# A change to a kernel

A Trainium2 kernel in raw Bass. Each change is traced through the code before it is run; then its result is given, and at the end why.

## The inputs

From the reference program:

~~~python
D_MODEL = 1024
BATCH = 1
SEQ = 512
DEPTH = 1
CTX_LEN = 256
GRID_W = 64
D_MIX = D_MODEL
D_CONV = D_MIX // 2
D_RWKV = D_MIX - D_CONV
RWKV_HEAD = 64
RWKV_HEADS = D_RWKV // RWKV_HEAD
W_LORA = 64
A_LORA = 64
G_LORA = 128
N_DIR = 2
D_FF = ((8 * D_MODEL // 3 + 127) // 128) * 128
PROJ = 3 * D_CONV + 3 * D_RWKV + W_LORA + A_LORA + G_LORA
RMS_EPS = 1e-6
GN_EPS = 64e-5
DECAY_SCALE = math.exp(-0.5)
MIX_WIDTH = D_MODEL
HG_HEADS = 4
HG_DK = 128
HG_DV = 128
HG_KEY_WIDTH = HG_HEADS * HG_DK
HG_VAL_WIDTH = HG_HEADS * HG_DV
HG_CHUNK = 64
ATT_HEADS = 8
ATT_KV_HEADS = 2
ATT_GROUP = ATT_HEADS // ATT_KV_HEADS
ATT_HD = 64
ATT_Q_WIDTH = ATT_HEADS * ATT_HD
ATT_KV_WIDTH = ATT_KV_HEADS * ATT_HD
WINDOW = 128
ATT_BLOCK = 128
HG_COLS = 2 * HG_KEY_WIDTH + 2 * HG_VAL_WIDTH
ATT_COLS = ATT_Q_WIDTH + 2 * ATT_KV_WIDTH
IN_COLS = HG_COLS + ATT_COLS
D_FF_2 = 2816
CONV_W = 3
EPS = 1e-6
_drawn_inputs = setup_inputs
def setup_inputs(seed=0):
    out = dict(first_inputs(seed))
    for name, value in second_inputs(seed + 1).items():
        if name != "x":
            out[name + "_2"] = value
    return out
def setup_inputs(seed=0):
    import zlib
    import numpy as np
    out = dict(_drawn_inputs(seed))
    spreads = {}
    factors = {'ctx': 3.706,
     'c_ctx': 8.0,
     'rw_w_up': 3.573,
     'rw_k_k': 8.0,
     'rw_k_a': 5.677,
     'rw_ln_g': 3.886,
     'rw_ln_b': 8.0,
     'ffn_conv_b': 8.0,
     'b_attn_2': 3.978,
     'hg_norm_w_2': 5.973,
     'sinks_2': 8.0,
     'norm_ffn_w_2': 3.902,
     'conv_b_2': 5.795,
     'final_norm_w_2': 2.865}
    for name, (base, spread) in spreads.items():
        noise = np.random.default_rng([zlib.crc32(name.encode()), seed]).standard_normal(out[name].shape)
        drawn = base * np.exp(spread * noise) if base else spread * noise
        out[name] = __import__('jax').numpy.asarray(drawn.astype(out[name].dtype))
    for name, factor in factors.items():
        out[name] = (out[name] * factor).astype(out[name].dtype)
    return out
~~~

## The kernel

This version passes the check below. Parts that the changes do not touch are left out, as marked.

~~~python
from contextlib import ExitStack
import numpy as np
import concourse.bass as bass
from concourse import mybir
F32 = mybir.dt.float32
F32R = mybir.dt.float32r
U32 = mybir.dt.uint32
ALU = mybir.AluOpType
ACT = mybir.ActivationFunctionType
AX = mybir.AxisListType
P = 128
D = 1024
KB = D // P
TX = 512
TC = 256
TT = TC + TX
# ... lines 17 to 21 left out
DECAY = float(np.exp(-0.5))
EPS = 1e-6
GN_EPS = 64e-5
HD = 64
L = 64
NJ = 4
NCC, NCX = TC // L, TX // L
NC = NCC + NCX
# ... lines 30 to 56 left out
def constants():
# ... lines 58 to 61 left out
    def both(a):
# ... lines 63 to 70 left out
    for d in range(2):
        late = 1 - d
# ... lines 73 to 79 left out
        before, upto = (t < s, t <= s) if d == 0 else (t > s, t >= s)
# ... lines 81 to 139 left out
def two_blocks(nc, xT, ctxT, vec, con, band, w8, w11, lora, gup, outT):
    with ExitStack() as ctx:
# ... lines 142 to 147 left out
        banks = [ctx.enter_context(nc.psum_tensor(f"bank{b}", [P, 512], F32)) for b in range(8)]
# ... lines 149 to 189 left out
        w_out = pieces("w_out", 0, at_kk)
# ... lines 191 to 200 left out
        class Area:
            def __init__(self, at=0, of=None):
                self.at, self.of = at, arena if of is None else of
            def take(self, *shape):
                n = int(np.prod(shape))
                a = self.of[:, self.at:self.at + n]
                self.at += n
                assert self.at <= NARENA, self.at
                names = " ".join(f"d{i}" for i in range(len(shape)))
                return a.rearrange(f"p ({names}) -> p {names}",
                                   **{f"d{i}": n for i, n in enumerate(shape)}) if len(shape) > 1 else a
        def vcol(name, *shape):
            o, w = VEC[name]
            a = v[:, o:o + w]
            if not shape:
                return a
            names = " ".join(f"d{i}" for i in range(len(shape)))
            return a.rearrange(f"p ({names}) -> p {names}", **{f"d{i}": n for i, n in enumerate(shape)})
# ... lines 219 to 225 left out
        def spread(a, *shape):
            return a.unsqueeze(len(a.shape)).broadcast_to([P, *shape])
        ident, ones, headones = kcol("ident"), kcol("ones"), kcol("headones")
# ... lines 229 to 241 left out
        kk = A1.take(4, TT)
        y_conv, rT, g_lo = px[:, 0:4], px[:, 12:16], px[:, 16]
        y_sum, bonus = px[:, 4:8], px[:, 8:12]
        kv_row = arena[:, 0:9 * TT]
        kT, vT, lowT = kv[:, 0:4], kv[:, 4:8], kv[:, 8]
# ... lines 247 to 253 left out
        acc_x = Area(staged + KB * TX).take(TX)
        NSUM = 5
        mod1 = mod[:, 0:2 * KB, :].rearrange("p (e k) c -> p e k c", e=2)
        ada_row = Area(2 * KB * P).take(4, 4 * P)
        gates = Area(staged).take(2, 2, NC, NJ, L)
# ... lines 259 to 266 stand in the diff
        v_x = xa.take(NCX, 2, NJ, L)
        v_c = px[:, 4:8].rearrange("p c (e j t) -> p c e j t", e=2, j=NJ)
        stat = rstd_c[:, 8:8 + 2 * NJ * (TT // P)].rearrange("p (b h) -> p b h", h=2 * NJ)
        AS, AV = Area(at_scan), Area(4 * TT)
        class Scan:
            def __init__(self):
                self.S = AS.take(2, NJ, HD)
                self.w6 = AS.take(NJ, L)
                self.Y1 = AS.take(NJ, L)
                self.pe = AS.take(NJ, L + 1)
# ... lines 277 to 282 stand in the diff
                self.X, self.Y = (AS.take(NJ, L) for _ in range(2))
# ... lines 284 to 294 stand in the diff
        assert AV.at <= 9 * TT
        A3 = Area(staged + 6144)
# ... lines 297 to 311 left out
        qh, kh, vv, g2, aq = (A5.take(4, TX) for _ in range(5))
# ... lines 313 to 316 left out
        cum = A5.take(4, TX)
# ... lines 318 to 358 left out
        class Steps:
            def __init__(self, eng, name):
                self.eng, self.sem, self.n, self.per, self.i = eng, s[name], 0, 0, 0
            def do(self, ins):
                ins.then_inc(self.sem, 1)
                self.n += 1
# ... lines 365 to 368 left out
            def end(self, turns):
# ... lines 370 to 376 left out
        def place(d, n):
            if n < NCC:
                return n * L if d == 0 else TC - L - n * L
            return TC + (n - NCC) * L if d == 0 else TT - L - (n - NCC) * L
# ... lines 381 to 384 left out
        HALVES = (slice(0, HD), slice(HD, P))
        def head(r):
            return r.start // HD
        def across(r):
            return HALVES[1 - head(r)]
        def values(d, n):
            c = place(d, n) // L
# ... lines 392 to 397 stand in the diff
        def four(b, at, w, of=None):
            return b[:, at:at + NJ * (of or w)].rearrange("p (j t) -> p j t", j=NJ)[:, :, 0:w]
# ... lines 400 to 408 left out
        def _(sp):
            def load(g, i, src, at, used):
                if used is not None:
                    sp.wait_ge(s[used[0]], used[1])
# ... lines 413 to 418 left out
                sp.dma_start(to, ap).then_inc(s[f"slot_in{g % 2}"], 16)
# ... lines 420 to 432 left out
            def load_paced(g, at, m, u):
                sp.wait_ge(s["product"], DONE[g - 2])
                to = ring[:, g % 2, :].rearrange("p (c n) -> p c n", c=2)
                for e in range(PARTS):
                    l = 3 + 2 * u + e // 2
                    sp.wait_ge(s[("nx_mm0", "dx_mm0")[e % 2]], 5 * m + l - 1)
                    c, half = e // 2, slice(KB * P // 2 * (e % 2), KB * P // 2 * (e % 2 + 1))
                    sp.dma_start(to[:, c, half], w8[2 * at + c][:, half]).then_inc(s[f"slot_in{g % 2}"], 16)
            sp.dma_start(v[:, :], vec).then_inc(s["vec_in"], 16)
# ... lines 442 to 445 left out
            sp.dma_start(k_[:, 0:NFIRST], con[:, 0:NFIRST]).then_inc(s["con_in"], 16)
            sp.dma_start(x[:, :, :], xT).then_inc(s["x_in"], 16)
            load_ada(0, 1)
            load(FIRST, 0, w8, 8, None)
            load_ada(1, KB)
            sp.dma_start(ctx_sb, ctxT).then_inc(s["ctx_in"], 16)
# ... lines 452 to 458 stand in the diff
            for u in range(2):
                load(g + u, 0, w8, 21 + u, FREED[g + u - 2])
# ... lines 461 to 464 left out
            sp.wait_ge(s["bh0"], 2 * NCC)
            sp.dma_start(gup_sb, gup).then_inc(s["gup_in"], 16)
# ... lines 467 to 469 left out
            for n, slot in enumerate((2, 3, 0, 1, 4, 5, 10, 8, 9, 6, 7)):
                g = SLOT["W_IN2"] + n
                load(g, 0, w8, 63 + slot, FREED[g - 2])
                if n == 3:
                    sp.dma_start(band_sb, band[:, 1, :]).then_inc(s["masks_in"], 16)
                    sp.dma_start(k_[:, AT_LEVEL:AT_LEVEL + NLEVEL], con[:, NCON:]).then_inc(s["masks_in"], 16)
# ... lines 476 to 478 left out
            for k in range(0, KB, 2):
                sp.wait_ge(s["normed"], 8 * KB + k + 2)
# ... lines 481 to 483 left out
        def _(pe):
            mm = nc.tensor.matmul
# ... lines 486 to 656 left out
            def done(name, d, count):
                if count > 0:
                    pe.wait_ge(s[f"{name}{d}"], count)
            def tiles(out, lhs, rhs):
                for j in range(NJ):
                    for r in HALVES:
# ... lines 663 to 683 stand in the diff
                for j in range(NJ):
                    at = (4 + j) * TT + L * c
                    last = nc.tensor.transpose(banks[6 + c % 2][:, P * j:P * j + P], kv_row[:, at:at + 2 * L], ident)
# ... lines 687 to 711 stand in the diff
                done("kt", d, q + 1)
                done("bh", d, 2 * q + 2)
                done("kh", d, 2 * q + 2)
                if isx:
                    done("rt", d, q - NCC + 1)
# ... lines 717 to 730 left out
            def turned(m, d):
                sc = scans[d]
                done("nk", d, 2 * m + 2)
                for j in range(NJ):
                    last = nc.tensor.transpose(bank[d][1][:, P * j:P * j + P], sc.bk[:, j].rearrange("p e t -> p (e t)"),
                                               ident)
                last.then_inc(s[f"tok_mm{d}"], 1)
            def state_in(n, d):
                sc = scans[d]
                done("nk", d, 2 * n + 2)
                done("S", d, n)
                v_in = values(d, n)
                for j in range(NJ):
                    out = bank[d][3][:, L * j:L * j + L]
                    for r in HALVES:
                        mm(out[across(r)], sc.ktrt[r, n % 3, j, 0:L], sc.S[r, n % 2, j, :], start=True, stop=False)
                    for e, r in enumerate(HALVES):
                        last = mm(out[across(r)], sc.nk[r, n % 2, e, j, 0:L], v_in[r, e, j, :], start=False, stop=True)
                last.then_inc(s[f"gu_mm{d}"], 1)
# ... lines 750 to 781 left out
            def nx(m, d, l):
                sc = scans[d]
                done("X", d, 5 * m + l - 1)
                if l == 2:
                    done("nk", d, 2 * m + 2)
                    done("Y", d, 5 * m)
                tiles(lambda j, r: bank[d][2][r, 32 * j:32 * j + 32], lambda j, r: sc.nk[r, m % 2, 1 - head(r), j, 0:L],
                      lambda j, r: side(sc.X[r, j, :], l, d)).then_inc(s[f"nx_mm{d}"], 1)
            def dx(m, d, l):
                sc = scans[d]
                done("w", d, 5 * m + l - 1)
                if l == 2:
                    done("Y1", d, m + 1)
                else:
                    done("Y", d, 5 * m + l - 2)
                turn = sc.Y1 if l == 2 else sc.Y
                if l < LEVELS:
                    last = tiles(lambda j, r: bank[d][2][r, 128 + 32 * j:160 + 32 * j], lambda j, r: turn[r, j, :],
                                 lambda j, r: sc.w[r, j, :])
                else:
                    last = tiles(lambda j, r: bank[d][2][r, 128 + 32 * j:160 + 32 * j], lambda j, r: sc.w6[r, j, :],
                                 lambda j, r: side(sc.Y[r, j, :], l, 1 - d))
                last.then_inc(s[f"dx_mm{d}"], 1)
            def gate_products(first, last):
                pe.wait_ge(s["g_sig"], 1)
# ... lines 807 to 822 left out
            both = (0, 1)
# ... lines 824 to 838 stand in the diff
                if n == NC - 1:
                    for d in both:
                        done("Y", d, 5 * NC)
                    gate_products(2, NJ)
# ... lines 843 to 848 stand in the diff
                    for d in both:
                        state_terms(n, d)
                if inv:
                    for d in both:
# ... lines 853 to 858 stand in the diff
                if ada:
                    ada_select(n)
                if n >= NCC:
                    for d in both:
                        results(n, d)
                if n == NC - 2:
                    gate_products(1, 2)
                if inv:
                    for d in both:
# ... lines 868 to 883 stand in the diff
                        dx(m, d, 6)
            for d in both:
                pe.wait_ge(s[f"y_out{d}"], NCX)
            for j in range(NJ):
                mm(y_means[j][:, :], headones, y_sum[:, j, :], start=True, stop=True).then_inc(s["y_mean"], 1)
# ... lines 889 to 1184 left out
        def _(se):
# ... lines 1186 to 1237 left out
            def split_normed(shift, to=hf_hi, src=hf):
                for k in range(KB):
                    se.wait_ge(s["h_f"], split_n[0] + k + 1)
                    bias = 0.0 if shift is None else shift[:, k:k + 1]
                    act_f(to[:, k, :], src[:, k, :], ACT.Copy if shift is None else ACT.Identity,
                          bias=bias).then_inc(s["h_hi"], 1)
# ... lines 1244 to 1268 left out
            def take(to, bank, product, **kw):
                se.wait_ge(s["product"], product)
                act_f(to, bank, ACT.Copy, **kw).then_inc(s["taken"], 1)
# ... lines 1272 to 1304 left out
            def key_squares(j):
                act_f(kk_sq[:, j, :], kT[:, j, :], ACT.Square, scale=vcol("kk")[:, j:j + 1]).then_inc(s["head_sq"], 1)
# ... lines 1307 to 1315 left out
            se.wait_ge(s["head_rec"], 1)
            act_f(stat_wide.rearrange("p b (h t) -> p b h t", t=HD), spread(stat, TT // P, 2 * NJ, HD), ACT.Sqrt).then_inc(s["head_root"], 1)
# ... lines 1318 to 1335 stand in the diff
            def update_in(n, d):
                done("gu_mm", d, 2 * n + 1)
                act_f(scans[d].gu, four(bank[d][3], 0, L), ACT.Copy, scale=-1.0).then_inc(s[f"gu{d}"], 1)
# ... lines 1339 to 1345 left out
            def state_padded(n, d):
# ... lines 1347 to 1349 left out
                for e, r in enumerate(HALVES):
                    act_f(state_pad[d][r, e], scans[d].S[r, n % 2], ACT.Copy).then_inc(s[f"Sp{d}"], 1)
            def decay_exps(q):
                for d, sc in enumerate(scans):
                    at, end = (1, L - 1) if d == 0 else (0, 0)
# ... lines 1355 to 1363 stand in the diff
            def tok_out(m, d):
                done("tok_mm", d, m + 1)
                done("ds_mm", d, m)
                act_f(scans[d].tok.rearrange("p j e t -> p (j e t)"), bank[d][1][:, :], ACT.Copy).then_inc(s[f"tok{d}"], 1)
            def first_result(n, d):
                done("y_mm", d, n - NCC + 1)
# ... lines 1370 to 1375 stand in the diff
                        ins = act_f(keys_made(d, q)[:, j, :], gates[:, d, 1, place(d, q) // L, j, :], ACT.Identity,
                                    scale=vcol("ka")[:, j:j + 1], bias=unka[:, j:j + 1])
                    ins.then_inc(s[f"kd{d}"], 1)
# ... lines 1379 to 1387 stand in the diff
                        update_in(n, d)
                    for d in range(2):
                        update_out(n, d)
# ... lines 1391 to 1402 stand in the diff
                if n == NC - 2:
                    for d in range(2):
                        done("kh", d, 2 * NC)
                        done("rt", d, NCX)
# ... lines 1407 to 1415 stand in the diff
                se.wait_ge(s["gate_bonus"], j + 1)
                act_f(gate_gain[:, j, :], gate_banks[j][:, :], ACT.Copy,
                      scale=vcol("lng")[:, j:j + 1]).then_inc(s["gate_gain"], 1)
            for d in range(2):
                se.wait_ge(s[f"y_mm{d}"], NCX)
# ... lines 1421 to 1433 left out
            def ffn(first, up, down, taken, name):
# ... lines 1435 to 1438 left out
                def first_tap(i, u):
# ... lines 1440 to 1443 left out
                    act_f(conv[u].rearrange("p (y x) -> p y x", y=GRID_H), pad[u][:, 0:GRID_H, 0:GRID_W], ACT.Identity,
                          scale=tap_w[u][:, 0:1], bias=tap_w[u][:, 9:10]).then_inc(s["first_tap"], 1)
# ... lines 1446 to 1481 left out
                def tile(i, m, last=False):
# ... lines 1483 to 1488 left out
                    if name == 1:
                        act_f(hf_b[:, mt, :], x[:, mt, :], ACT.Square,
                              scale=vcol("fin")[:, mt]).then_inc(s["squares"], 1)
# ... lines 1492 to 1504 left out
            def taken2(t):
                if t < 20:
                    high(w_in2[t % 2], SLOT["W_IN2"] + t // 2 + 1, KB, t % 2 * KB, p_in2 + t + 1, 0, 0)
                bank, bias = banks[t % 2][:, :], vcol("batt")
# ... lines 1509 to 1664 left out
        def _(pool):
# ... lines 1666 to 1673 left out
            for d, sc in enumerate(scans):
                nc.gpsimd.memset(sc.S, 0.0).then_inc(s["presets"], 1)
                nc.gpsimd.memset(sc.w6, 0.0).then_inc(s["presets"], 1)
                nc.gpsimd.memset(sc.pe[:, :, (L if d else 0):(L if d else 0) + 1], 1.0).then_inc(s["presets"], 1)
                nc.gpsimd.tensor_tensor(sc.Y1, ident[:, 0:L].unsqueeze(1).broadcast_to([P, NJ, L]),
                                        ident[:, L:P].unsqueeze(1).broadcast_to([P, NJ, L]),
                                        ALU.add).then_inc(s["presets"], 1)
            def done(name, d, count):
                if count > 0:
                    pool.wait_ge(s[f"{name}{d}"], count)
# ... lines 1684 to 1738 stand in the diff
                if q + 1 < NC:
# ... lines 1740 to 1743 left out
            def accumulate(pairs, base):
                n = len(pairs)
                for k in range(1, KB - 1):
                    pool.wait_ge(s["squares"], base + n * (k + 1))
                    for e, (acc, sq) in enumerate(pairs):
                        if k > 1:
                            steps.last(n - 1 if k < KB - 2 else n - 1 - e)
                        ins = nc.gpsimd.tensor_tensor(acc, sq[:, 0, :] if k == 1 else acc, sq[:, k, :], ALU.add)
# ... lines 1752 to 1777 left out
        def _(dve):
# ... lines 1779 to 1841 left out
            for k in range(1, NSUM):
# ... lines 1843 to 1845 left out
                ins = V.tensor_tensor(acc_x, h[:, 0, :] if k == 1 else acc_x, h[:, k, :], ALU.add)
# ... lines 1847 to 1925 left out
            for j in range(NJ):
                V.scalar_tensor_tensor(rkr[:, j, :], rT[:, j, :], vcol("rk")[:, j:j + 1], kT[:, j, TC:TT], ALU.mult,
                                       ALU.mult).then_inc(s["rkr"], 1)
# ... lines 1929 to 1931 left out
            steps.do(V.tensor_scalar(stat.rearrange("p b h -> p (b h)"), banks[7][:, 0:8 * (TT // P)], 1e-24, None,
                                     ALU.max))
            steps.last()
            V.reciprocal(stat.rearrange("p b h -> p (b h)"),
# ... lines 1936 to 1944 stand in the diff
                turned = banks[6 + c % 2][:, :].rearrange("p (j e t) -> p e j t", j=NJ, e=2)
                for e, r in enumerate(HALVES):
                    if 0 <= c + e < NC:
                        ins = V.tensor_copy((v_c[:, c + e] if c + e < NCC else v_x[:, c + e - NCC])[r, e], turned[r, e])
# ... lines 1949 to 1955 stand in the diff
                    dve.wait_ge(s[f"{name}{d}"], count)
# ... lines 1957 to 1959 left out
                return mask.unsqueeze(1).broadcast_to([P, NJ, mask.shape[-1]])
# ... lines 1961 to 1966 stand in the diff
                V.tensor_tensor_scan(to, reset, gate, 0.0, ALU.mult, ALU.add).then_inc(s[f"cum{d}"], 1)
            def w_out(m, d, l):
                sc = scans[d]
                done("nx_mm", d, 5 * m + l - 1)
                to = sc.w if l < LEVELS else sc.w6[:, :, 32 * d:32 * d + 32]
                V.tensor_tensor(to, four(bank[d][2], 0, 32), over(maskw[:, d, l - 2]), ALU.mult).then_inc(s[f"w{d}"], 1)
            def x_out(m, d, l):
# ... lines 1974 to 1976 left out
                early = sides(sc.X, l, d)
                V.tensor_tensor(early, add, early, ALU.add).then_inc(s[f"X{d}"], 1)
# ... lines 1979 to 1984 left out
            def y_last(m, d):
# ... lines 1986 to 1988 left out
                late = sc.Y[:, :, 32 * (1 - d):32 * (1 - d) + 32]
                V.tensor_tensor(late, four(bank[d][2], 128, 32), late, ALU.add).then_inc(s[f"Y{d}"], 1)
            def first_level(q, d):
                sc = scans[d]
                done("nk", d, 2 * q + 2)
                done("dx_mm", d, 5 * (q - 1) + 1)
                late = sc.Y1.rearrange("p j (b e) -> p j b e", e=2)[:, :, :, 1 - d]
                for e, r in enumerate(HALVES):
                    data = sc.nk[:, q % 2, 1 - e, :, 0:L].rearrange("p j (b e) -> p j b e", e=2)[:, :, :, 1 - d]
                    ins = V.copy_predicated(late[r], over(masky1[:, d]).bitcast(U32)[r], data[r])
                ins.then_inc(s[f"Y1{d}"], 1)
            def first_turned(q, d):
                sc = scans[d]
                done("Y1", d, q + 1)
                done("nx_mm", d, 5 * q)
                V.transpose(flat(sc.X), flat(sc.Y1)).then_inc(s[f"X{d}"], 1)
# ... lines 2005 to 2010 left out
            def state_out(n):
                for d, sc in enumerate(scans):
                    done("ds_mm", d, n + 1)
# ... lines 2014 to 2020 stand in the diff
                done("y_out", 1 - d, NC - n)
                at = place(d, n) - TC
# ... lines 2023 to 2034 stand in the diff
                m, q = n + 1, n + 2
                inv, prep, ada = 0 <= m < NC, q < NC, -1 <= n < 7
# ... lines 2037 to 2042 stand in the diff
                        x_turned(m, d, 2)
                if 0 <= n < NC - 1:
                    state_out(n)
                if inv:
# ... lines 2047 to 2052 left out
                if ada:
                    at = 16 + 4 * (n + 1)
# ... lines 2055 to 2063 stand in the diff
                    for j in range(NJ):
                        dve.wait_ge(s["gate_mm"], j + 1)
                        V.scalar_tensor_tensor(bonus[:, j, :], bonus[:, j, :], vcol("lnb")[:, j:j + 1], gate_banks[j][:, :],
# ... lines 2067 to 2073 left out
                if inv:
                    for d in both:
                        w_out(m, d, 4)
# ... lines 2077 to 2106 stand in the diff
                                       ALU.add).then_inc(s["y_centred"], 1)
            def y_gated(j):
# ... lines 2109 to 2118 left out
            for j in range(NJ):
# ... lines 2120 to 2126 left out
                V.tensor_tensor(y_rwkv[:, j, :], gate_gain[:, j, :], bonus[:, j, :], ALU.add).then_inc(s["mixed"], 1)
# ... lines 2128 to 2214 left out
            def taps_grid(i, u):
                to = conv[u].rearrange("p (y x) -> p y x", y=GRID_H)
                for n in range(1, 9):
                    if n > 1:
                        steps.last()
                    ins = V.scalar_tensor_tensor(to, pad[u][:, n // 3:n // 3 + GRID_H, n % 3:n % 3 + GRID_W],
# ... lines 2221 to 2224 left out
            def taps_causal(i, u):
# ... lines 2226 to 2228 left out
                for n in range(1, 3):
                    steps.last()
                    ins = V.scalar_tensor_tensor(conv[u], pad1[u][:, n:n + TX], v[:, bass.ds(f0 + n, 1)], conv[u],
# ... lines 2232 to 2263 left out
            def decay(l):
# ... lines 2265 to 2269 left out
                early, late = halves(flat2(cum), l)
# ... lines 2271 to 2274 left out
            def scale(l):
# ... lines 2276 to 2291 left out
            def states(first, last):
                for n in range(first, last):
# ... lines 2294 to 2297 left out
                    else:
                        dve.wait_ge(s["h_S"], n)
                        for hd in range(NH):
                            ins = V.scalar_tensor_tensor(S_in[n + 1][:, hd, :], S_in[n][:, hd, :],
# ... lines 2302 to 2452 left out
def _arrange(a):
# ... lines 2454 to 2467 left out
    w8 = np.concatenate([ada[:16], _tiles(w_in), ada[16:], _tiles(g["w_out"][0]), _tiles(up1),
                         _tiles(w_in2), _tiles(w_out2), _tiles(up2)])
    w11 = np.concatenate([_halves(g["ffn_w_down"][0]), _halves(g["w_down_2"][0])])
    lora = np.zeros((P, 2, 2, 4, P), np.float32)
# ... lines 2472 to 2521 left out
~~~

## The check

Each version is built for the chip and then run in the instruction-level simulator with its race detector on. The run must end, and the outputs must be finite and agree with the reference within bounds. A version can fail by a data race, a semaphore race, a deadlock, NaN or inf, wrong values, a read of memory that it has not written, or a refusal by the build. The simulator fills memory that was never written with NaN and refuses most reads of bytes that still belong to an earlier tile.

## Change 1, to the kernel above

~~~diff
--- before.py
+++ after.py
@@ -259,8 +259,6 @@
         at_scan = staged + 4 * NC * NJ * L
         kk_sq = Area(9 * TT + 4 * TX).take(NJ, TT)
         at_up = at_scan + 4 * KB * P
-        up = Area(at_up).take(2, 2, 4, P)
-        rkr = Area(at_up + 16 * P).take(4, TX)
         gup_sb = gates[:, 0, 1, 2:4].rearrange("p n j t -> p (n j t)")
         xa = Area(0, x[:, :, :].rearrange("p k t -> p (k t)"))
         stat_wide = Area(0, x[:, :, :].rearrange("p k t -> p (k t)")).take(TT // P, 2 * NJ * HD)
@@ -277,6 +275,7 @@
             def rest(self, d):
                 A = AS if d else AV
                 self.ktrt = A.take(3, NJ, 2 * L)
+                self.at_nk = A.at
                 self.nk = A.take(2, 2, NJ, 2 * L)
                 self.cum = [rstd[:, NJ * L * d:NJ * L * d + NJ * L].rearrange("p (j t) -> p j t", j=NJ), AS.take(NJ, L)]
                 self.bk = AS.take(NJ, 2, L)
@@ -284,11 +283,15 @@
                 self.gu = A.take(NJ, L)
                 self.w = AS.take(NJ, 32)
                 self.tok = AS.take(NJ, 2, L)
-                self.plast = AS.take(4, NJ)
+                self.plast = AS.take(3, NJ)
         scans = [Scan(), Scan()]
         assert AS.at <= at_up
         for d, sc in enumerate(scans):
             sc.rest(d)
+        at_up2 = scans[1].at_nk + 2 * NJ * 2 * L
+        up = Area(at_up2).take(2, 4, P)
+        rkr = Area(at_up2 - 4 * TX).take(4, TX)
+        assert at_up2 - 4 * TX >= at_up
         state_pad = [gates[:, d, 1, 0:2] for d in range(2)]
         unka = AS.take(NJ)
         ada_row2 = AS.take(4, P)
@@ -392,6 +395,8 @@
             return v_c[:, c] if c < NCC else v_x[:, c - NCC]
         def keys_made(d, q):
             return gates[:, d, 0, place(d, q - 1) // L] if q else scans[d].tok[:, 0:2].rearrange("p j e t -> p (j e) t")
+        TOKEN_GATE_BANKS = ((0, 1), (2, 3), (6, 7), (2, 3), (6, 7), (3, 7), (3, 7), (3, 7))
+        TOKEN_GATES_AFTER = (3, 4, 4, 4 + 2, 4 + 3, 4 + 5, 4 + 6, 4 + 7)
         def met(n):
             return NCC - 1 - n if n < NCC else 2 * NCC + NCX - 1 - n
         bank = [banks[0:4], banks[4:8]]
@@ -452,7 +457,9 @@
             load_stage("W_IN", w8, 8, 1)
             sp.dma_start(k_[:, NFIRST:NCON], con[:, NFIRST:NCON]).then_inc(s["con_in2"], 16)
             sp.wait_ge(s["product"], DONE[SLOT["W_IN"] - 1])
-            sp.dma_start(up.rearrange("p a b c d -> p (a b c d)"), lora).then_inc(s["lora_in"], 16)
+            for k, r in enumerate(HALVES):
+                sp.dma_start(up[r].rearrange("p d j t -> p d (j t)"),
+                             lora[r].rearrange("p (d k n) -> p d k n", d=2, k=2)[:, :, k]).then_inc(s["lora_in"], 16)
             load_stage("W_INB", w8, 16)
             load_stage("W_INC", w8, 17)
             g = SLOT["ADA2"]
@@ -663,21 +670,27 @@
                         last = mm(out(j, r), lhs(j, r), rhs(j, r), start=True, stop=True)
                 return last
             def kk_spread(j):
-                if j:
-                    pe.wait_ge(s["pre_out"], j)
+                if j > 1:
+                    pe.wait_ge(s["pre_out"], j - 1)
+                early, late = banks[7 - 2 * (j % 2)], banks[6 - 2 * (j % 2)]
                 for b in range(TT // P):
-                    out = banks[7][:, P * b:P * b + P] if b < 2 else banks[6][:, P * (b - 2):P * (b - 2) + P]
+                    out = early[:, P * b:P * b + P] if b < 2 else late[:, P * (b - 2):P * (b - 2) + P]
                     last = nc.tensor.transpose(out, stat_wide[:, b, P * j:P * j + P], ident)
                 last.then_inc(s["pre_mm"], 1)
-            def gate_terms(i):
-                d, j = i // NJ, i % NJ
-                w, a, c = banks[3 * (i % 2):3 * (i % 2) + 3]
+            def context_gates(i):
+                d = i // 2
                 if i >= 2:
                     pe.wait_ge(s["gate"], i - 1)
-                for k, (out, r) in enumerate(((w, HALVES[0]), (a, HALVES[1]))):
-                    mm(out[:, :], up[r, d, k, j, :], lowT[r, TC:TT], start=True, stop=True)
-                for k in range(2):
-                    last = mm(c[:, TC * k:TC * k + TC], up[:, d, k, j, :], lowT[:, 0:TC], start=True, stop=True)
+                for j in range(2):
+                    for k, r in enumerate(HALVES):
+                        last = mm(banks[2 * (i % 2) + k][:, TC * j:TC * j + TC], up[r, d, 2 * (i % 2) + j, :],
+                                  lowT[r, 0:TC], start=True, stop=True)
+                last.then_inc(s["z_mm"], 1)
+            def token_gates(i):
+                d, j = i // NJ, i % NJ
+                pe.wait_ge(s["gate"], TOKEN_GATES_AFTER[i])
+                for k, r in enumerate(HALVES):
+                    last = mm(banks[TOKEN_GATE_BANKS[i][k]][:, :], up[r, d, j, :], lowT[r, TC:TT], start=True, stop=True)
                 last.then_inc(s["z_mm"], 1)
             def values_turned(c):
                 pe.wait_ge(s["pre_out"], 2 * NJ + max(c, 0))
@@ -687,25 +700,31 @@
                 last.then_inc(s["pre_mm"], 1)
             def bonus_sum(j):
                 pe.wait_ge(s["pre_out"], NJ + max(j - 1, 0))
-                mm(banks[6 + j % 2][:, :], headones, rkr[:, j, :], start=True, stop=True).then_inc(s["pre_mm"], 1)
+                mm(banks[4 + j % 2][:, :], headones, rkr[:, j, :], start=True, stop=True).then_inc(s["pre_mm"], 1)
             pe.wait_ge(s["taken"], TAKEN_IN)
             pe.wait_ge(s["head_root"], 1)
-            pe.wait_ge(s["lora_in"], 16)
             kk_spread(0)
+            kk_spread(1)
+            pe.wait_ge(s["lora_in"], 32)
             pe.wait_ge(s["low_tanh"], 1)
-            gate_terms(0)
-            for j in range(1, NJ):
-                kk_spread(j)
-                gate_terms(j)
-            for i in range(NJ):
-                gate_terms(NJ + i)
+            context_gates(0)
+            context_gates(1)
+            kk_spread(2)
+            context_gates(2)
+            kk_spread(3)
+            context_gates(3)
             pe.wait_ge(s["rkr"], NJ)
             for j in range(NJ):
                 bonus_sum(j)
             for c in range(-1, NC):
                 values_turned(c)
-            pe.wait_ge(s["gate"], 2 * NJ)
+                if c == 3:
+                    token_gates(0)
+                if c == 7:
+                    token_gates(1)
             pe.wait_ge(s["pre_out"], 2 * NJ + NC + 1)
+            token_gates(2)
+            pe.wait_ge(s["gate"], 4 + 1)
             pe.wait_ge(s["presets"], 8)
             def scores(q, d):
                 sc, isx = scans[d], q >= NCC
@@ -824,15 +843,20 @@
             for n in range(-2, NC):
                 m, q = n + 1, n + 2
                 inv, prep, ada = 0 <= m < NC, q < NC, -1 <= n < 7
-                if 0 <= m < NC - 1:
+                if n == 0:
+                    pe.wait_ge(s["gate"], 4 + 2 * NJ)
+                if n >= 0:
+                    for d in both:
+                        state_in(n, d)
+                if m == 0:
+                    token_gates(5)
                     for d in both:
                         turned(m, d)
-                if n >= 0:
-                    for d in both:
-                        state_in(n, d)
                 if inv:
                     for d in both:
                         nx(m, d, 2)
+                if m == 0:
+                    token_gates(6)
                 if n >= 0:
                     for d in both:
                         updates(n, d)
@@ -843,6 +867,8 @@
                 if inv:
                     for d in both:
                         dx(m, d, 2)
+                if m == 0:
+                    token_gates(7)
                 if ada:
                     ada_parts(n)
                 if 0 <= n < NC - 1:
@@ -853,6 +879,9 @@
                         nx(m, d, 3)
                 if n == NC - 2:
                     gate_products(0, 1)
+                if 0 < m < NC - 1:
+                    for d in both:
+                        turned(m, d)
                 if inv:
                     for d in both:
                         dx(m, d, 3)
@@ -868,16 +897,20 @@
                         nx(m, d, 4)
                     for d in both:
                         dx(m, d, 4)
+                    for d in both:
+                        nx(m, d, 5)
                 if prep:
                     scores(q, 0)
+                if q == 0:
+                    token_gates(3)
                 if inv:
                     for d in both:
-                        nx(m, d, 5)
+                        dx(m, d, 5)
                 if prep:
                     scores(q, 1)
+                if q == 0:
+                    token_gates(4)
                 if inv:
-                    for d in both:
-                        dx(m, d, 5)
                     for d in both:
                         nx(m, d, 6)
                     for d in both:
@@ -1318,18 +1351,25 @@
             take_xc(1, 1)
             se.wait_ge(s["taken"], TAKEN_IN)
             act_f(lowT[0:64, :], lowT[0:64, :], ACT.Tanh).then_inc(s["low_tanh"], 1)
-            for i in range(2 * NJ):
+            gate_bias = vcol("wa0", 2, 2, NJ)
+            for i in range(4):
+                d = i // 2
+                se.wait_ge(s["z_mm"], i + 1)
+                for k in range(2):
+                    for j in range(2):
+                        at = 2 * (i % 2) + j
+                        last = act_f(gates[:, d, k, 0:NCC, at, :],
+                                     banks[2 * (i % 2) + k][:, TC * j:TC * j + TC].rearrange("p (n t) -> p n t", t=L),
+                                     ACT.Sigmoid, bias=gate_bias[:, d, k, at:at + 1])
+                last.then_inc(s["gate"], 1)
+            def token_gates(i):
                 d, j = i // NJ, i % NJ
-                w, a, c = banks[3 * (i % 2):3 * (i % 2) + 3]
-                se.wait_ge(s["z_mm"], i + 1)
-                for k, b in enumerate((w, a)):
-                    bias = vcol("wa0", 2, 2, NJ)[:, d, k, j:j + 1]
-                    act_f(gates[:, d, k, NCC:NC, j, :], b[:, :].rearrange("p (n t) -> p n t", t=L), ACT.Sigmoid,
-                          bias=bias)
-                    last = act_f(gates[:, d, k, 0:NCC, j, :],
-                                 c[:, TC * k:TC * k + TC].rearrange("p (n t) -> p n t", t=L), ACT.Sigmoid, bias=bias)
+                se.wait_ge(s["z_mm"], 4 + i + 1)
+                for k in range(2):
+                    last = act_f(gates[:, d, k, NCC:NC, j, :],
+                                 banks[TOKEN_GATE_BANKS[i][k]][:, :].rearrange("p (n t) -> p n t", t=L), ACT.Sigmoid,
+                                 bias=gate_bias[:, d, k, j:j + 1])
                 last.then_inc(s["gate"], 1)
-            act_f(g_lo, g_lo, ACT.Sigmoid).then_inc(s["g_sig"], 1)
             def done(name, d, count):
                 if count > 0:
                     se.wait_ge(s[f"{name}{d}"], count)
@@ -1355,9 +1395,9 @@
                     done("cum", d, q + 1)
                     done("kt", d, q)
                     done("rt", d, q - NCC)
-                    done("S", d, q - 3)
+                    done("S", d, q - 2)
                     act_f(sc.pe[:, :, at:at + L], sc.cum[q % 2], ACT.Exp, scale=-DECAY).then_inc(s[f"pe{d}"], 1)
-                    act_f(sc.plast[:, q % 4, :], sc.cum[q % 2][:, :, end], ACT.Exp, scale=-DECAY).then_inc(s[f"pe{d}"], 1)
+                    act_f(sc.plast[:, q % 3, :], sc.cum[q % 2][:, :, end], ACT.Exp, scale=-DECAY).then_inc(s[f"pe{d}"], 1)
                 for d, sc in enumerate(scans):
                     done("pe", d, 2 * q + 2)
                     act_f(sc.cum[q % 2], sc.cum[q % 2], ACT.Exp, scale=DECAY).then_inc(s[f"einv{d}"], 1)
@@ -1370,6 +1410,8 @@
                 at = place(d, n) - TC
                 act_f(y_sum[:, :, at:at + L], four(bank[d][0], 0, L), ACT.Copy).then_inc(s[f"y_out{d}"], 1)
             def keys_in(q):
+                if q == NCC:
+                    se.wait_ge(s["gate"], 4 + 2 * NJ)
                 for d in range(2):
                     done("cum", d, q)
                     for j in range(NJ):
@@ -1379,9 +1421,14 @@
             se.wait_ge(s["presets"], 8)
             steps.do(act_f(unka, vcol("ka"), ACT.Copy, scale=-1.0, bias=1.0))
             steps.last()
+            se.wait_ge(s["gate"], 4)
+            decay_exps(0)
             keys_in(0)
-            decay_exps(0)
-            for n in range(-2, NC):
+            keys_in(1)
+            for i in range(2 * NJ):
+                token_gates(i)
+            act_f(g_lo, g_lo, ACT.Sigmoid).then_inc(s["g_sig"], 1)
+            for n in range(-1, NC):
                 m, q = n + 1, n + 2
                 if n >= 0:
                     for d in range(2):
@@ -1391,12 +1438,16 @@
                 if n >= NCC:
                     for d in range(2):
                         state_padded(n, d)
+                if q < NC:
+                    decay_exps(q)
                 if -1 <= n < 7:
                     se.wait_ge(s["product"], DONE[SLOT["ADA2"] + 2 * (n + 1) + 1])
                     act_f(ada_row2.rearrange("p m t -> p (m t)"), banks[0][:, :], ACT.Copy).then_inc(s["ada_row"], 1)
                 if 0 <= m < NC - 1:
                     for d in range(2):
                         tok_out(m, d)
+                if q + 1 < NC:
+                    keys_in(q + 1)
                 if NCC <= n < NCC + NCX // 2:
                     for d in range(2):
                         first_result(n, d)
@@ -1407,9 +1458,6 @@
                     for j in range(4):
                         act_f(ycv[0][:, j, :], y_conv[:, j, :], ACT.Copy).then_inc(s["h_hi"], 1)
                     split_first("W_OUT")
-                if q + 1 < NC:
-                    decay_exps(q + 1)
-                    keys_in(q + 1)
             for d in range(2):
                 done("rt", d, NCX)
             for j in range(NJ):
@@ -1684,55 +1732,66 @@
             steps = Steps(pool, "pool_step")
             def times(to, a, b, name, d):
                 nc.gpsimd.tensor_tensor(to, a, b, ALU.mult).then_inc(s[f"{name}{d}"], 1)
-            pool.wait_ge(s["pre_out"], NJ)
-            pool.wait_ge(s["gate"], 2 * NJ)
             def undecayed(q):
+                if q == NCC:
+                    pool.wait_ge(s["gate"], 4 + 2 * NJ)
                 for d in range(2):
-                    at, a, kd = place(d, q), gates[:, d, 1, place(d, q) // L], keys_made(d, q)
+                    at, a = place(d, q), gates[:, d, 1, place(d, q) // L]
                     done("kd", d, q + 1)
                     steps.do(nc.gpsimd.tensor_tensor(a, a, kk[:, :, at:at + L], ALU.mult))
-                    steps.do(nc.gpsimd.tensor_tensor(kd, kd, kT[:, :, at:at + L], ALU.mult))
+                    steps.do(nc.gpsimd.tensor_tensor(keys_made(d, q), keys_made(d, q), kT[:, :, at:at + L], ALU.mult))
             def rows_decayed(q, d):
                 sc, at = scans[d], place(d, q)
                 done("pe", d, 2 * q + 1)
                 done("gu_mm", d, 2 * (q - 3) + 1)
                 times(sc.ktrt[:, q % 3, :, 0:L], kk[:, :, at:at + L], sc.pe[:, :, d:d + L], "kt", d)
-                if q >= NCC:
-                    at -= TC
-                    done("y_mm", d, q - 3 - NCC + 1)
-                    times(sc.ktrt[:, q % 3, :, L:2 * L], rT[:, :, at:at + L], sc.pe[:, :, 1 - d:1 - d + L], "rt", d)
-            def keys_decayed(q, d):
-                sc = scans[d]
-                done("einv", d, q + 1)
-                done("tok_mm", d, q)
-                for e, r in enumerate(HALVES):
-                    if e:
-                        done("bh", d, 2 * q + 1)
-                    times(sc.bk[r, :, 1 - e, :], gates[r, d, 1, place(d, q) // L], sc.cum[q % 2][r], "bh", d)
-                for e, r in enumerate(HALVES):
-                    if e:
-                        done("kh", d, 2 * q + 1)
-                    else:
-                        done("bh", d, 2 * q + 2)
-                    times(sc.bk[r, :, e, :], keys_made(d, q)[r], sc.cum[q % 2][r], "kh", d)
-                done("kh", d, 2 * q + 2)
+            def results_decayed(q, d):
+                sc, at = scans[d], place(d, q) - TC
+                done("y_mm", d, q - 3 - NCC + 1)
+                times(sc.ktrt[:, q % 3, :, L:2 * L], rT[:, :, at:at + L], sc.pe[:, :, 1 - d:1 - d + L], "rt", d)
+            def erase_decayed(q, d, e):
+                sc, r = scans[d], HALVES[e]
+                times(sc.bk[r, :, 1 - e, :], gates[r, d, 1, place(d, q) // L], sc.cum[q % 2][r], "bh", d)
+            def keys_decayed(q, d, e):
+                sc, r = scans[d], HALVES[e]
+                times(sc.bk[r, :, e, :], keys_made(d, q)[r], sc.cum[q % 2][r], "kh", d)
+            pool.wait_ge(s["pre_out"], NJ)
+            pool.wait_ge(s["gate"], 4)
             undecayed(0)
             steps.last()
-            keys_decayed(0, 0)
+            for d in range(2):
+                done("einv", d, 1)
+                for e in range(2):
+                    erase_decayed(0, d, e)
+                    keys_decayed(0, d, e)
+                    done("kh", d, e + 1)
+            pool.wait_ge(s["pre_mm"], 2 * NJ)
+            rows_decayed(0, 1)
             pool.wait_ge(s["pre_out"], 2 * NJ)
-            keys_decayed(0, 1)
-            rows_decayed(0, 1)
             pool.wait_ge(s["pre_mm"], 2 * NJ + NC + 1)
             rows_decayed(0, 0)
             undecayed(1)
             for q in range(1, NC):
                 for d in range(2):
                     rows_decayed(q, d)
+                if q >= NCC:
+                    for d in range(2):
+                        results_decayed(q, d)
                 steps.last()
                 done("kt", 1, q + 1)
                 done("rt", 1, q - NCC + 1)
                 for d in range(2):
-                    keys_decayed(q, d)
+                    done("einv", d, q + 1)
+                    done("tok_mm", d, q)
+                    for e in range(2):
+                        done("bh", d if e else 0, 2 * q + (e or 2 * d))
+                        erase_decayed(q, d, e)
+                done("bh", 1, 2 * q + 2)
+                for d in range(2):
+                    for e in range(2):
+                        done("kh", d if e else 0, 2 * q + (e or 2 * d))
+                        keys_decayed(q, d, e)
+                done("kh", 1, 2 * q + 2)
                 if q == NCC:
                     for a in state_pad:
                         nc.gpsimd.memset(a, 0.0).then_inc(s["pad_S"], 1)
@@ -1936,9 +1995,9 @@
                          stat.rearrange("p b h -> p (b h)")).then_inc(s["head_rec"], 1)
             for j in range(NJ):
                 dve.wait_ge(s["pre_mm"], j + 1)
-                V.scalar_tensor_tensor(kk[:, j, TC:TT], kT[:, j, TC:TT], vcol("kk")[:, j:j + 1], banks[6][:, :],
+                V.scalar_tensor_tensor(kk[:, j, TC:TT], kT[:, j, TC:TT], vcol("kk")[:, j:j + 1], banks[6 - 2 * (j % 2)][:, :],
                                        ALU.mult, ALU.mult)
-                V.scalar_tensor_tensor(kk[:, j, 0:TC], kT[:, j, 0:TC], vcol("kk")[:, j:j + 1], banks[7][:, 0:TC],
+                V.scalar_tensor_tensor(kk[:, j, 0:TC], kT[:, j, 0:TC], vcol("kk")[:, j:j + 1], banks[7 - 2 * (j % 2)][:, 0:TC],
                                        ALU.mult, ALU.mult).then_inc(s["pre_out"], 1)
             def values_out(c):
                 dve.wait_ge(s["pre_mm"], 2 * NJ + c + 2)
@@ -1949,7 +2008,7 @@
                 ins.then_inc(s["pre_out"], 1)
             def bonus_out(j):
                 dve.wait_ge(s["pre_mm"], NJ + j + 1)
-                V.tensor_tensor(bonus[:, j, :], banks[6 + j % 2][:, :], vT[:, j, TC:TT],
+                V.tensor_tensor(bonus[:, j, :], banks[4 + j % 2][:, :], vT[:, j, TC:TT],
                                 ALU.mult).then_inc(s["pre_out"], 1)
             def done(name, d, count):
                 if count > 0:
@@ -1961,6 +2020,8 @@
             def running_sums(q, d):
                 done("bh", d, 2 * q - 2)
                 done("kh", d, 2 * q - 2)
+                if q == NCC:
+                    dve.wait_ge(s["gate"], 4 + 2 * NJ)
                 to, gate = flat(scans[d].cum[q % 2]), flat(gates[:, d, 0, place(d, q) // L])
                 if d == 1:
                     to, gate = to[:, ::-1], gate[:, ::-1]
@@ -2014,7 +2075,7 @@
                     done("einv", d, n + 1)
                     steps.do(V.tensor_tensor(sc.S[:, (n + 1) % 2], four(bank[d][3], 0, L), sc.S[:, n % 2], ALU.add))
                     steps.last()
-                    V.tensor_tensor(sc.S[:, (n + 1) % 2], sc.S[:, (n + 1) % 2], spread(sc.plast[:, n % 4, :], NJ, HD),
+                    V.tensor_tensor(sc.S[:, (n + 1) % 2], sc.S[:, (n + 1) % 2], spread(sc.plast[:, n % 3, :], NJ, HD),
                                     ALU.mult).then_inc(s[f"S{d}"], 1)
             def second_result(n, d):
                 done("y_mm", d, n - NCC + 1)
@@ -2023,12 +2084,13 @@
                 y = y_sum[:, :, at:at + L]
                 V.tensor_tensor(y, four(bank[d][0], 0, L), y, ALU.add).then_inc(s[f"y_out{d}"], 1)
             both = (0, 1)
-            dve.wait_ge(s["gate"], 2 * NJ)
-            dve.wait_ge(s["presets"], 8)
-            for d in both:
-                running_sums(0, d)
             for j in range(NJ):
                 bonus_out(j)
+            dve.wait_ge(s["gate"], 4)
+            dve.wait_ge(s["presets"], 8)
+            for q in range(2):
+                for d in both:
+                    running_sums(q, d)
             for c in range(-1, NC):
                 values_out(c)
             for n in range(-2, NC):
@@ -2037,6 +2099,9 @@
                 if inv:
                     for d in both:
                         w_out(m, d, 2)
+                if 1 < q < NC:
+                    for d in both:
+                        running_sums(q, d)
                 if inv:
                     for d in both:
                         x_out(m, d, 2)
@@ -2055,9 +2120,6 @@
                     dve.wait_ge(s["ada_turned"], KB + n + 2)
                     V.tensor_tensor(mod[:, at:at + 4, :], banks[4][:, 0:8].rearrange("p (m c) -> p m c", c=2),
                                     spread(vcol("adab")[:, at:at + 4], 4, 2), ALU.add).then_inc(s["mod"], 1)
-                if q + 1 < NC:
-                    for d in both:
-                        running_sums(q + 1, d)
                 if n == NC - 1:
                     for c in range(2):
                         low_up("W_OUT", 0, 0, c)
@@ -2077,30 +2139,28 @@
                     for d in both:
                         x_out(m, d, 4)
                         x_turned(m, d, 4)
+                    for d in both:
+                        w_out(m, d, 5)
                 if prep:
                     scores_out(q, 0)
                 if inv:
                     for d in both:
-                        w_out(m, d, 5)
-                if prep:
-                    first_level(q, 0)
-                if inv:
-                    for d in both:
                         x_out(m, d, 5)
+                    for d in both:
                         x_turned(m, d, 5)
-                    w_out(m, 0, 6)
-                if prep:
-                    first_turned(q, 0)
-                if inv:
-                    w_out(m, 1, 6)
                 if prep:
                     scores_out(q, 1)
                 if inv:
                     for d in both:
+                        w_out(m, d, 6)
+                if prep:
+                    for d in both:
+                        first_level(q, d)
+                    for d in both:
+                        first_turned(q, d)
+                if inv:
+                    for d in both:
                         y_last(m, d)
-                if prep:
-                    first_level(q, 1)
-                    first_turned(q, 1)
             for j in range(NJ):
                 dve.wait_ge(s["y_mean"], j + 1)
                 V.scalar_tensor_tensor(yc[:, j, :], y_means[j][:, :], -1.0 / HD, y_sum[:, j, :], ALU.mult,
~~~

### Trace

1. Inventory, in diff order.
 - Layout: `up` shrinks to (2,4,P) and moves to `at_up2`. `rkr` moves below it. `plast` goes from 4 to 3 slots.
 - Tables `TOKEN_GATE_BANKS` and `TOKEN_GATES_AFTER` are added.
 - sp: two half DMAs of `lora`, so `lora_in` reaches 32.
 - PE: `kk_spread` alternates banks 7/6 and 5/4. Gates split into `context_gates` (banks 0-3) and `token_gates`. Bonus moves to banks 4/5. `turned`, `state_in`, `nx` 5 and `dx` 5 are reordered.
 - Scalar: gates are split, `decay_exps` and `keys_in` are reordered, the loop starts at -1, and `S` is waited to q-2.
 - Pool: `erase_decayed`, `keys_decayed` and `results_decayed` are split and reordered.
 - DVE: bank numbers change, `running_sums` runs two ahead at the start, and the tail of levels 5/6 is reordered.

2. Layout in elements. Each `Scan()` takes 512+256+256+260 = 1284, and two take 2568. `rest(0)` takes from AS 256+512+512+128+512+12 = 1932, giving 4500. Scan 1's `ktrt` is 4500..6036, so `at_nk` = 6036 and `at_up2` = 7060. `up` is 7060..8084, exactly scan 1's `nk` slot 1. `rkr` is 5012..7060, which is `ktrt` slots 1 and 2 plus `nk` slot 0. `assert at_up2 - 4 * TX >= at_up` reads 5012 >= 4096 and holds. The old pair filled 4096..8192, so no new bytes are claimed overall. The new `up` lies where `rkr` was, and its DMA comes earlier than the old `rkr` write. The earlier users of those bytes are in lines left out, so nothing is concluded from them.

3. Do scan writes hit a live `rkr`? `rows_decayed(0, 1)` writes slot 0, 4500..5012, which ends where `rkr` begins. Slot 1 is written after `pre_mm` reaches 2*NJ+NC+1 = 21, past all four bonus products. `nk` slot 0 follows PE's scores(0,1), also past them.

4. Is `up` overwritten before `token_gates(7)`? Slot 1 of `nk` belongs to q=1, whose scores PE issues at n=-1 after `token_gates(7)`. The Trainium skill states that matmuls complete in program order, so a DVE write that needs scores(1,1) comes after the last read of `up`.

5. `lowT` is now read late too. AV starts at 4*TT: `ktrt` 0..1536, `nk` 1536..3584, `gu` 3584..3840. `lowT` is 3072..3840. `nk` slot 1 of scan 0 overlaps it, but scores(1,0) follows `token_gates(7)`. `gu` is first written by `update_in(0, 0)`, after the scalar queue has consumed every token gate. Both overlaps are ordered.

6. The lora DMA: half k receives `[:, :, k]`, a (2,512) block per partition matching `up[r]` as (2,4*128). The wait is 32, the sum of both DMAs, and no intermediate value is used. Context products now contract 64 rows, `lowT[r, 0:TC]`, all loaded.

7. Context banks: i=0 uses 0,1; i=1 uses 2,3; i=2 waits gate 1; i=3 waits gate 2. Each bank gets two 256-column closed products from one row tile. The other row tile writes the neighbouring bank, so two row tiles never share one. The scalar side uses the same `2 * (i % 2) + j`.

8. Token banks and thresholds.
 - i=0 on (0,1) waits 3, when context 2 is read.
 - i=1 on (2,3) waits 4.
 - i=2 on (6,7) follows `pre_out` 2*NJ+NC+1, the last value copy.
 - i=3 on (2,3) waits 6 = 4+2, when i=1 is read.
 - i=4 on (6,7) waits 7.
 - i=5 on (3,7) waits 9, after i=3 and i=4. i=6 waits 10 and i=7 waits 11.
 Before scores(0,0), gate 5 frees banks 0,1. The score body is left out. At n=-1, `nx` and `dx` use banks 2 and 6 and `turned` uses 1 and 5. `state_in(0)` needs bank 3, and `if n == 0` waits for gate 12.

9. kk and bonus banks: `kk_spread(2)` waits `pre_out` 1 for banks 7/6 and `kk_spread(3)` waits 2 for 5/4. DVE reads `banks[6 - 2 * (j % 2)]` and `banks[7 - 2 * (j % 2)]`, which match. `bonus_sum(0)` and `bonus_sum(1)` wait `pre_out` 4; `bonus_sum(2)` waits 5. Values in 6/7 start at `pre_out` 8.

10. Can the scalar queue deadlock, sitting in `token_gates(7)` until z_mm 12? PE must first run n=-2 scores (kt 1, bh 2, kh 2), then `turned(0)`, `nx(0)` level 2 and `dx(0)` level 2. Those need `decay_exps(0)`, `keys_in(0)`, pool q=0, and DVE's `scores_out`, `first_turned` and `w_out(0, d, 2)`. None needs a scalar instruction after `token_gates(7)`. `keys_in(1)` needs cum 1, which DVE issues before the values. scores(1,0) does need `decay_exps(1)`, but comes after `token_gates(7)` on PE.

11. Middle trip n=0, q=2. Scalar `decay_exps(2)` waits cum 3, from DVE's `running_sums(2)` after `w_out(1, d, 2)`; kt 2 is pool q=1. `keys_in(3)` follows `tok_out(1)`, which needs tok_mm 2 from `turned(1)` after `nx` level 3. Pool's `keys_decayed(2)` also needs tok_mm 2, and scores(2) comes later on PE. No cycle forms.

12. `plast` slot q%3 was last read by `state_out(q-3)`, which raises S to q-2; the wait is `done("S", d, q - 2)`. At n this asks S >= n, raised in the preceding DVE trip. `cum[q % 2]` is rewritten after bh and kh 2q-2, the reads of q-2. `keys_in(q)` waits cum q before overwriting the gate row of q-1. At q = 4, DVE, pool and scalar each wait for gate 12.

13. Pool increments at q=0: erase e=0, keys e=0, wait kh 1, then e=1. Cores 0-3 take erase e=0 and keys e=0 in order, so kh 1 covers bh 1. For q>=1 the waits run bh0 2q, bh0 2q+1, bh0 2q+2, bh1 2q+1, then bh1 2q+2; kh follows the same pattern. Every half is serialised. `tok` holding key 0 is overwritten by `tok_out(0)` only after tok_mm 1, which follows kh 2.

14. Solver tail. `nx` 5 needs X 5m+4, so `x_out` 4 has read bank 2. `dx` 5 waits w 5m+4, so `w_out` 5 is past its PSUM read. `first_turned(q)` overwrites X after nx_mm 5q, the level-6 read. `y_last` now follows it and writes only Y. The next `nx` level 2 waits Y 5m before rewriting bank 2. DVE's `scores_out(q,1)` precedes `w_out` 6, as on PE. For the trip n = NC-2, prep is false and the order reduces to levels 5, 6 and `y_last`.

15. Weighing. No printed line yields a fault. The riskiest new access is the late read of `up` and `lowT` by `token_gates(7)` in bytes that become `nk` slot 1 and, for part of `lowT`, `gu`. It is closed by PE order ahead of scores(1, ·) and, for `gu`, by the scalar queue. What remains uncertain is the earlier occupant of 7060..8084 and the hidden score banks. The forecast is that the version passes.

Verdict before the run: it passes the check (chance of passing: 77 in 100).

### Result

The version passed the check. It also gave the right result on a Trainium2 chip.

## Why change 1 passed

A near version failed with a data race:

~~~text
RaceCondition: Serialization hazard (Pool instruction with Q7 core 0 reading SBUF partitions 64-79 then Pool instruction with Q7 core 4 reading SBUF partitions 64-79): the earlier instruction is Pool instruction #34 and engine Pool is only synchronized with Pool instructions through #26 when the current instruction issues; two Q7 cores both reading, or both writing, the same 16 SBUF partitions at the same time can corrupt data and hang the Pool engine (seen on trn2 hardware). Make the Pool engine wait for the earlier instruction's completion before it issues the current one.
Earlier instruction:
[cut]
~~~

From that version to this one:

~~~diff
--- before.py
+++ after.py
@@ -1765,4 +1765,5 @@
                     erase_decayed(0, d, e)
                     keys_decayed(0, d, e)
+                    done("kh", d, e + 1)
             pool.wait_ge(s["pre_mm"], 2 * NJ)
             rows_decayed(0, 1)
@@ -1770,7 +1771,4 @@
             pool.wait_ge(s["pre_mm"], 2 * NJ + NC + 1)
             rows_decayed(0, 0)
-            for d in range(2):
-                done("bh", d, 2)
-                done("kh", d, 2)
             undecayed(1)
             for q in range(1, NC):
~~~

Pool changes here from half-width to full-width instructions. The settled rule counts Q7 cores from the operand's start partition. A half on `HALVES[1]` therefore has core 0 on partitions 64-79, while a full-width instruction has core 4 there. The message states that two cores both reading, or both writing, the same 16 partitions is a hazard unless Pool waits for the earlier completion.

At q=0 eight halves run, followed by the full-width `rows_decayed(0, 1)`. The near version's only waits between them were `pool.wait_ge(s["pre_mm"], 2 * NJ)` and the `done("pe", d, 2 * q + 1)` inside `rows_decayed`, which count PE and scalar work and not Pool work. Its `done("kh", d, 2)` stood after both `rows_decayed` calls. The message reports instruction #34 with synchronization only through #26. That gap equals the eight halves, so the pair is likely the last `keys_decayed(0, 1, 1)` and `rows_decayed(0, 1)`.

This version puts `done("kh", d, e + 1)` inside the loop. Its last trip waits for kh1 = 2 before any full-width instruction. The erase half of the same trip ran earlier on the same cores, so it is covered. For q >= 1, `done("kh", 1, 2 * q + 2)` does this, and in the earlier kernel `done("kh", d, 2 * q + 2)` ended each `keys_decayed`.

The trace in hindsight. The forecast was right. Step 13 came nearest: it places cores 0-3 on the halves, says "kh 1 covers bh 1" and recites the waits. For Pool's own waits at q=0 it names only "wait kh 1, then e=1" and leaves out Pool's wait for kh 2, the one that separates the last upper half from full-width `rows_decayed(0, 1)`. The half-to-full change of cores was never asked about, so the real risk was only partly closed. Step 15 ranked `up` and `lowT` as riskiest instead. Steps 2 and 8 rested partly on left-out lines: the earlier occupant of 7060..8084 and the score banks. The pass settles both for the simulator, and the chip run gave the right result.

To carry over. When Pool instructions on partitions 64-127 are reordered or their waits moved, check that Pool waits for the last upper-half instruction before the next full-width one, because different Q7 cores then touch the same 16 partitions.
